# Second part of the weight low-half split moved from GpSimd to the Vector engine for most stream steps

A Trainium2 kernel in raw Bass, reviewed for correctness before it was run.

## The reference

~~~python
import math
import jax
import jax.numpy as jnp
from jax import lax
import numpy as np
D_MODEL = 1024
BATCH = 1
SEQ = 256
DEPTH = 2
N_EVEN = (DEPTH + 1) // 2
N_ODD = DEPTH // 2
D_HYENA = D_MODEL // 2
HYENA_ORDER = 2
SHORT_CONV = 3
FILTER_EMB = 33
FILTER_ORDER = 64
DECAY_FAST_PCT = 0.3
DECAY_SLOW_PCT = 1.5
DECAY_TARGET = 1e-2
HEAD_DIM = 64
N_Q_HEADS = (D_MODEL - D_HYENA) // HEAD_DIM
N_KV_HEADS = 2
WINDOW = 128
BLOCK = 128
D_IN0 = (HYENA_ORDER + 1) * D_HYENA + (N_Q_HEADS + 2 * N_KV_HEADS) * HEAD_DIM
RWKV_HEAD = 64
RWKV_HEADS = D_MODEL // RWKV_HEAD
LORA_W = 64
LORA_A = 64
LORA_G = 160
GN_EPS = 64e-5
D_FF = 2816
NORM_EPS = 1e-6
kernel_name = 'hybrid_hyena_swa_rwkv7_macaron_encoder'
def rms_norm(x, g, eps=NORM_EPS):
    xf = x.astype(jnp.float32)
    y = xf * lax.rsqrt(jnp.mean(xf * xf, axis=-1, keepdims=True) + eps)
    return (y * g.astype(jnp.float32)).astype(x.dtype)
def swiglu(x, w_gate, w_up, w_down):
    return (jax.nn.silu(x @ w_gate) * (x @ w_up)) @ w_down
def alibi_slopes(n_heads):
    return 2.0 ** (-8.0 * jnp.arange(1, n_heads + 1, dtype=jnp.float32) / n_heads)
def hyena_filter(L, f1_w, f1_b, f2_w, f2_b, f3_w, f3_b, f4_w, sin_freq):
    f32 = jnp.float32
    pos = jnp.arange(L, dtype=f32)
    t = pos / max(L - 1, 1)
    bands = (FILTER_EMB - 1) // 2
    freqs = jnp.linspace(1e-4, bands - 1, bands, dtype=f32)
    ang = (2.0 * math.pi / L) * pos[:, None] * freqs[None, :]
    z = jnp.concatenate([t[:, None], jnp.cos(ang), -jnp.sin(ang)], axis=-1)
    freq = sin_freq.astype(f32)
    hf = jnp.sin(freq * (z @ f1_w.astype(f32) + f1_b.astype(f32)))
    hf = jnp.sin(freq * (hf @ f2_w.astype(f32) + f2_b.astype(f32)))
    hf = jnp.sin(freq * (hf @ f3_w.astype(f32) + f3_b.astype(f32)))
    hf = hf @ f4_w.astype(f32)
    deltas = jnp.abs(jnp.linspace(math.log(DECAY_TARGET) / DECAY_SLOW_PCT,
                                  math.log(DECAY_TARGET) / DECAY_FAST_PCT, D_HYENA, dtype=f32))
    window = jnp.exp(-t[:, None] * deltas[None, :])
    h_f = hf[:, :D_HYENA] * window
    h_b = hf[:, D_HYENA:] * window
    filt = jnp.concatenate([h_f[:1] + h_b[:1], h_f[1:], jnp.zeros((1, D_HYENA), f32), h_b[:0:-1]], axis=0)
    return filt / jnp.sum(jnp.abs(filt), axis=0, keepdims=True)
def hyena_mixer(u, conv_w, conv_b, f1_w, f1_b, f2_w, f2_b, f3_w, f3_b, f4_w, sin_freq, hy_bias):
    B, L, _ = u.shape
    up = jnp.pad(u, ((0, 0), (1, 1), (0, 0)))
    uc = up[:, :-2] * conv_w[0] + up[:, 1:-1] * conv_w[1] + up[:, 2:] * conv_w[2] + conv_b
    x0, x1, v = jnp.split(uc, HYENA_ORDER + 1, axis=-1)
    z = (v * x1).astype(jnp.float32)
    filt = hyena_filter(L, f1_w, f1_b, f2_w, f2_b, f3_w, f3_b, f4_w, sin_freq)
    n = 2 * L
    conv = jnp.fft.irfft(jnp.fft.rfft(z, n=n, axis=1) * jnp.fft.rfft(filt, n=n, axis=0)[None], n=n, axis=1)[:, :L]
    y = conv + z * hy_bias.astype(jnp.float32)
    return y.astype(u.dtype) * x0
def windowed_gqa(q, k, v, q_gain, k_gain, sink):
    f32 = jnp.float32
    B, L, Hq, D = q.shape
    G = Hq // N_KV_HEADS
    nb = L // BLOCK
    q = rms_norm(q, q_gain)
    k = rms_norm(k, k_gain)
    qb = q.reshape(B, nb, BLOCK, N_KV_HEADS, G, D)
    def band(t):
        tp = jnp.pad(t, ((0, 0), (BLOCK, BLOCK), (0, 0), (0, 0))).reshape(B, nb + 2, BLOCK, N_KV_HEADS, D)
        return jnp.concatenate([tp[:, :-2], tp[:, 1:-1], tp[:, 2:]], axis=2)
    kb, vb = band(k), band(v)
    s = jnp.einsum('bnqhgd,bnshd->bnhgqs', qb, kb).astype(f32) * (D ** -0.5)
    kpos = jnp.arange(3 * BLOCK) - BLOCK
    dist = jnp.arange(BLOCK)[:, None] - kpos[None, :]
    key_abs = jnp.arange(nb)[:, None] * BLOCK + kpos[None, :]
    valid = (jnp.abs(dist) <= WINDOW)[None] & ((key_abs >= 0) & (key_abs < L))[:, None, :]
    slopes = alibi_slopes(Hq).reshape(N_KV_HEADS, G)
    s = s - slopes[:, :, None, None] * jnp.abs(dist).astype(f32)
    s = jnp.where(valid[None, :, None, None], s, -1e30)
    sink_l = sink.astype(f32).reshape(N_KV_HEADS, G)[None, None, :, :, None, None]
    m = jnp.maximum(jnp.max(s, axis=-1, keepdims=True), sink_l)
    p = jnp.exp(s - m)
    p = p / (jnp.sum(p, axis=-1, keepdims=True) + jnp.exp(sink_l - m))
    o = jnp.einsum('bnhgqs,bnshd->bnqhgd', p.astype(vb.dtype), vb)
    return o.reshape(B, L, Hq * D)
def hyena_attention_mixer(h, w_in, conv_w, conv_b, f1_w, f1_b, f2_w, f2_b, f3_w, f3_b, f4_w,
                          sin_freq, hy_bias, q_gain, k_gain, sink, w_out):
    B, L, _ = h.shape
    u = h @ w_in
    n_hy = (HYENA_ORDER + 1) * D_HYENA
    n_q = N_Q_HEADS * HEAD_DIM
    n_kv = N_KV_HEADS * HEAD_DIM
    u_hy, q, k, v = jnp.split(u, [n_hy, n_hy + n_q, n_hy + n_q + n_kv], axis=-1)
    y_hy = hyena_mixer(u_hy, conv_w, conv_b, f1_w, f1_b, f2_w, f2_b, f3_w, f3_b, f4_w, sin_freq, hy_bias)
    y_at = windowed_gqa(q.reshape(B, L, N_Q_HEADS, HEAD_DIM), k.reshape(B, L, N_KV_HEADS, HEAD_DIM),
                        v.reshape(B, L, N_KV_HEADS, HEAD_DIM), q_gain, k_gain, sink)
    return jnp.concatenate([y_hy, y_at], axis=-1) @ w_out
def rwkv7_bidir_mixer(h, mu, w_r, w_k, w_v, w_o, w0, w1, w2, a0, a1, a2, g1, g2,
                      k_k, k_a, r_k, ln_w, ln_b):
    f32 = jnp.float32
    B, L, C = h.shape
    H, N = RWKV_HEADS, RWKV_HEAD
    hp = jnp.pad(h, ((0, 0), (1, 1), (0, 0)))
    xx = 0.5 * (hp[:, :-2] + hp[:, 2:]) - h
    xr, xw, xk, xv, xa, xg = (h + xx * mu[i] for i in range(6))
    r = (xr @ w_r).astype(f32)
    k = (xk @ w_k).astype(f32)
    v = (xv @ w_v).astype(f32)
    g = jax.nn.sigmoid(xg @ g1) @ g2
    lw = jnp.einsum('zblr,zrc->zblc', jnp.tanh(jnp.einsum('blc,zcr->zblr', xw, w1)), w2).astype(f32)
    w_log = -jax.nn.softplus(-(w0.astype(f32)[:, None, None, :] + lw)) - 0.5
    decay = jnp.exp(-jnp.exp(w_log))
    la = jnp.einsum('zblr,zrc->zblc', jnp.einsum('blc,zcr->zblr', xa, a1), a2).astype(f32)
    a = jax.nn.sigmoid(a0.astype(f32)[:, None, None, :] + la)
    kk = (k * k_k.astype(f32)).reshape(B, L, H, N)
    kk = (kk / jnp.maximum(jnp.linalg.norm(kk, axis=-1, keepdims=True), 1e-12)).reshape(B, L, C)
    k_dir = k[None] * (1.0 + (a - 1.0) * k_a.astype(f32))
    b_dir = kk[None] * a
    def time_major(t2):
        t2 = jnp.stack([t2[0], t2[1][:, ::-1]])
        return t2.reshape(2, B, L, H, N).transpose(2, 0, 1, 3, 4)
    def shared(t):
        return time_major(jnp.stack([t, t]))
    def step(S, inp):
        r_t, w_t, k_t, v_t, a_t, b_t = inp
        sa = jnp.einsum('zbhvk,zbhk->zbhv', S, a_t)
        S = S * w_t[..., None, :] + sa[..., :, None] * b_t[..., None, :] + v_t[..., :, None] * k_t[..., None, :]
        return S, jnp.einsum('zbhvk,zbhk->zbhv', S, r_t)
    xs = (shared(r), time_major(decay), time_major(k_dir), shared(v), shared(-kk), time_major(b_dir))
    _, ys = lax.scan(step, jnp.zeros((2, B, H, N, N), f32), xs)
    ys = ys.transpose(1, 2, 0, 3, 4)
    y = ys[0] + ys[1][:, ::-1]
    mean = jnp.mean(y, axis=-1, keepdims=True)
    var = jnp.mean(jnp.square(y - mean), axis=-1, keepdims=True)
    y = ((y - mean) * lax.rsqrt(var + GN_EPS)).reshape(B, L, C) * ln_w.astype(f32) + ln_b.astype(f32)
    k_bonus = 0.5 * (k_dir[0] + k_dir[1])
    bonus = jnp.sum((r * k_bonus * r_k.astype(f32).reshape(C)).reshape(B, L, H, N), axis=-1, keepdims=True) * v.reshape(B, L, H, N)
    y = y + bonus.reshape(B, L, C)
    return (y.astype(h.dtype) * g) @ w_o
def setup_inputs(seed: int = 0) -> dict:
    key = jax.random.key(seed)
    ks = iter(jax.random.split(key, 64))
    f32 = jnp.float32
    C, F = D_MODEL, D_FF
    def nrm(shape, scale):
        return scale * jax.random.normal(next(ks), shape, f32)
    def gain(shape):
        return 1.0 + 0.02 * jax.random.normal(next(ks), shape, f32)
    def unif(shape, lo, hi):
        return jax.random.uniform(next(ks), shape, f32, lo, hi)
    n_hy = (HYENA_ORDER + 1) * D_HYENA
    inp = {}
    inp['x'] = nrm((BATCH, SEQ, C), 1.0)
    inp['ffn1_norm'] = gain((DEPTH, C))
    inp['ffn1_wg'] = nrm((DEPTH, C, F), C ** -0.5)
    inp['ffn1_wu'] = nrm((DEPTH, C, F), C ** -0.5)
    inp['ffn1_wd'] = nrm((DEPTH, F, C), F ** -0.5)
    inp['mix_norm'] = gain((DEPTH, C))
    inp['ffn2_norm'] = gain((DEPTH, C))
    inp['ffn2_wg'] = nrm((DEPTH, C, F), C ** -0.5)
    inp['ffn2_wu'] = nrm((DEPTH, C, F), C ** -0.5)
    inp['ffn2_wd'] = nrm((DEPTH, F, C), F ** -0.5)
    inp['ab_w_in'] = nrm((N_EVEN, C, D_IN0), C ** -0.5)
    inp['ab_conv_w'] = nrm((N_EVEN, SHORT_CONV, n_hy), SHORT_CONV ** -0.5)
    inp['ab_conv_b'] = nrm((N_EVEN, n_hy), 0.02)
    inp['hy_f1_w'] = nrm((N_EVEN, FILTER_EMB, FILTER_ORDER), FILTER_EMB ** -0.5)
    inp['hy_f1_b'] = nrm((N_EVEN, FILTER_ORDER), 0.1)
    inp['hy_f2_w'] = nrm((N_EVEN, FILTER_ORDER, FILTER_ORDER), FILTER_ORDER ** -0.5)
    inp['hy_f2_b'] = nrm((N_EVEN, FILTER_ORDER), 0.1)
    inp['hy_f3_w'] = nrm((N_EVEN, FILTER_ORDER, FILTER_ORDER), FILTER_ORDER ** -0.5)
    inp['hy_f3_b'] = nrm((N_EVEN, FILTER_ORDER), 0.1)
    inp['hy_f4_w'] = nrm((N_EVEN, FILTER_ORDER, 2 * D_HYENA), FILTER_ORDER ** -0.5)
    inp['hy_sin_freq'] = gain((N_EVEN, FILTER_ORDER))
    inp['hy_bias'] = nrm((N_EVEN, D_HYENA), 1.0)
    inp['attn_q_norm'] = gain((N_EVEN, HEAD_DIM))
    inp['attn_k_norm'] = gain((N_EVEN, HEAD_DIM))
    inp['attn_sink'] = nrm((N_EVEN, N_Q_HEADS), 0.5)
    inp['ab_w_out'] = nrm((N_EVEN, C, C), C ** -0.5)
    inp['rw_mu'] = unif((N_ODD, 6, C), 0.0, 1.0)
    inp['rw_w_r'] = nrm((N_ODD, C, C), C ** -0.5)
    inp['rw_w_k'] = nrm((N_ODD, C, C), C ** -0.5)
    inp['rw_w_v'] = nrm((N_ODD, C, C), C ** -0.5)
    inp['rw_w_o'] = nrm((N_ODD, C, C), C ** -0.5)
    inp['rw_w0'] = unif((N_ODD, 2, C), -6.5, -1.5)
    inp['rw_w1'] = nrm((N_ODD, 2, C, LORA_W), C ** -0.5)
    inp['rw_w2'] = nrm((N_ODD, 2, LORA_W, C), 0.1 * LORA_W ** -0.5)
    inp['rw_a0'] = nrm((N_ODD, 2, C), 0.1)
    inp['rw_a1'] = nrm((N_ODD, 2, C, LORA_A), C ** -0.5)
    inp['rw_a2'] = nrm((N_ODD, 2, LORA_A, C), 0.1 * LORA_A ** -0.5)
    inp['rw_g1'] = nrm((N_ODD, C, LORA_G), C ** -0.5)
    inp['rw_g2'] = nrm((N_ODD, LORA_G, C), LORA_G ** -0.5)
    inp['rw_k_k'] = 0.85 + nrm((N_ODD, C), 0.02)
    inp['rw_k_a'] = gain((N_ODD, C))
    inp['rw_r_k'] = nrm((N_ODD, RWKV_HEADS, RWKV_HEAD), 0.1)
    inp['rw_ln_w'] = gain((N_ODD, C))
    inp['rw_ln_b'] = nrm((N_ODD, C), 0.02)
    return inp
def reference(x, ffn1_norm, ffn1_wg, ffn1_wu, ffn1_wd, mix_norm, ffn2_norm, ffn2_wg, ffn2_wu, ffn2_wd,
              ab_w_in, ab_conv_w, ab_conv_b, hy_f1_w, hy_f1_b, hy_f2_w, hy_f2_b, hy_f3_w, hy_f3_b,
              hy_f4_w, hy_sin_freq, hy_bias, attn_q_norm, attn_k_norm, attn_sink, ab_w_out,
              rw_mu, rw_w_r, rw_w_k, rw_w_v, rw_w_o, rw_w0, rw_w1, rw_w2, rw_a0, rw_a1, rw_a2,
              rw_g1, rw_g2, rw_k_k, rw_k_a, rw_r_k, rw_ln_w, rw_ln_b):
    for layer in range(DEPTH):
        x = x + 0.5 * swiglu(rms_norm(x, ffn1_norm[layer]), ffn1_wg[layer], ffn1_wu[layer], ffn1_wd[layer])
        h = rms_norm(x, mix_norm[layer])
        j = layer // 2
        if layer % 2 == 0:
            x = x + hyena_attention_mixer(h, ab_w_in[j], ab_conv_w[j], ab_conv_b[j], hy_f1_w[j], hy_f1_b[j],
                                          hy_f2_w[j], hy_f2_b[j], hy_f3_w[j], hy_f3_b[j], hy_f4_w[j],
                                          hy_sin_freq[j], hy_bias[j], attn_q_norm[j], attn_k_norm[j],
                                          attn_sink[j], ab_w_out[j])
        else:
            x = x + rwkv7_bidir_mixer(h, rw_mu[j], rw_w_r[j], rw_w_k[j], rw_w_v[j], rw_w_o[j], rw_w0[j],
                                      rw_w1[j], rw_w2[j], rw_a0[j], rw_a1[j], rw_a2[j], rw_g1[j], rw_g2[j],
                                      rw_k_k[j], rw_k_a[j], rw_r_k[j], rw_ln_w[j], rw_ln_b[j])
        x = x + 0.5 * swiglu(rms_norm(x, ffn2_norm[layer]), ffn2_wg[layer], ffn2_wu[layer], ffn2_wd[layer])
    return x
_drawn_inputs = setup_inputs
def setup_inputs(seed=0):
    import zlib
    import numpy as np
    out = dict(_drawn_inputs(seed))
    spreads = {}
    factors = {'ffn1_norm': 3.711,
     'ffn2_norm': 5.498,
     'hy_f1_b': 4.045,
     'hy_f2_b': 3.692,
     'hy_f3_b': 2.864,
     'hy_sin_freq': 8.0,
     'attn_q_norm': 8.0,
     'attn_k_norm': 8.0,
     'attn_sink': 8.0,
     'rw_w1': 22.18,
     'rw_w2': 8.0,
     'rw_a0': 3.636,
     'rw_a1': 4.308,
     'rw_a2': 4.324,
     'rw_k_k': 58.552,
     'rw_k_a': 28.126,
     'rw_ln_w': 57.64,
     'rw_ln_b': 60.104,
     'ab_conv_b': 6.253}
    for name, (base, spread) in spreads.items():
        noise = np.random.default_rng([zlib.crc32(name.encode()), seed]).standard_normal(out[name].shape)
        drawn = base * np.exp(spread * noise) if base else spread * noise
        out[name] = jnp.asarray(drawn.astype(out[name].dtype))
    for name, factor in factors.items():
        out[name] = (out[name] * factor).astype(out[name].dtype)
    return out
~~~

## The kernel before

This version passed the check below.

Parts that the change does not touch are left out, as marked.

~~~python
import math
from contextlib import ExitStack
import numpy as np
import concourse.bass as bass
from concourse import mybir
P = 128
C = 1024
L = 256
CT = C // P
F = 2816
FT = F // P
HT = 4
NQ, NKV, HD = 8, 2, 64
LORA_G = 160
CH = 64
NCH = L // CH
NU = 2 * NCH
BLK = CT * P
FILTER_EMB, FILTER_ORDER = 33, 64
DECAY = math.exp(-0.5)
FFN_STEPS = FT + 1
IN_STEPS, OUT_STEPS, RKV_STEPS, O_STEPS = 6, 3, 10, 4
IN_ORDER = [16, 12, 13, 14, 15, 17, 4, 8, 5, 9, 6, 10, 7, 11, 0, 1, 2, 3]
MIX1_ORDER = "k0 k1 k2 k3 k4 k5 k6 k7 r0 r1 r2 l0 r3 r4 l1 r5 r6 l2 r7 v0 l3 v1 v2 x0 v3 v4 x1 v5 v6 v7".split()
S_FFN = [0, 0, 0, 0]
S_FFN[0] = 0
S_IN = FFN_STEPS
S_OUT = S_IN + IN_STEPS
S_FFN[1] = S_OUT + OUT_STEPS
S_FFN[2] = S_FFN[1] + FFN_STEPS
S_RKV = S_FFN[2] + FFN_STEPS
S_O = S_RKV + RKV_STEPS
S_FFN[3] = S_O + O_STEPS
STEPS = S_FFN[3] + FFN_STEPS
def blocks_in(s):
    for s0 in S_FFN:
        if s == s0:
            return 2
        if s == s0 + FT:
            return 1
    return {S_OUT + 2: 2, S_O + 3: 1}.get(s, 3)
_names = [("ffn1_norm", 2 * CT), ("mix_norm", 2 * CT), ("ffn2_norm", 2 * CT), ("conv_w", 3 * 12), ("conv_b", 12),
          ("hy_bias", HT), ("mu", 6 * CT), ("w0", 2 * CT), ("a0", 2 * CT), ("k_k", CT), ("k_a", CT), ("r_k", CT),
          ("ln_w", CT), ("ln_b", CT), ("q_gain", 1), ("k_gain", 1), ("sink", NQ), ("f_b", 3), ("freq", 1)]
COL = {}
# ... lines 46 to 49 left out
NPAR = _at
LEVELS = [2, 4, 8, 16, 32]
ARENA = 18390
_cn = [("ones", P), ("ident", P), ("istack", CH), ("blockones", P), ("sel", CT * 16), ("selt", CT * P), ("perm", P),
       ("first", 2 * CH), ("first_incl", 2 * P), ("strict_incl", 2 * P), ("level", len(LEVELS) * 2 * CH), ("reset", L)]
CC = {}
# ... lines 56 to 59 left out
NCONST = _at
_hn = [("cos", 2 * L), ("sin", 2 * L), ("icos", 2 * L), ("isin", 2 * L), ("dist", 2 * L), ("window", 2 * 512),
       ("feat", L)]
HC = {}
# ... lines 64 to 67 left out
NHC = _at
NFW = 3 * FILTER_ORDER + 2 * 512
def build(nc, io):
    fp32 = mybir.dt.float32
    f32r = mybir.dt.float32r
    ALU = mybir.AluOpType
    ACT = mybir.ActivationFunctionType
    AX = mybir.AxisListType
    xT, stream, par_d, const_d, hconst_d, fw_d, out = io
    ctx = ExitStack()
    with ctx:
        def sb(name, shape, dt=fp32):
            return ctx.enter_context(nc.sbuf_tensor(name, shape, dt))
        def sem(name):
            return ctx.enter_context(nc.semaphore(name))
        X = sb("X", [P, CT, L])
        h_offset = nc.sbuf_base
        HX = sb("HX", [P, CT, 2, L], f32r)
        HH, HL = HX[:, :, 0, :], HX[:, :, 1, :]
        XSQ = sb("XSQ", [P, CT, L])
        raw = sb("raw", [P, 2, 3 * BLK])
        w_offset = nc.sbuf_base
        WH = sb("WH", [P, 2, 3 * BLK], f32r)
        WL = sb("WL", [P, 2, 3 * BLK], f32r)
        p_offset = nc.sbuf_base
        PH = sb("PH", [P, 2, L], f32r)
        PL = sb("PL", [P, 2, L], f32r)
# ... lines 95 to 104 left out
        gu_bank = ctx.enter_context(nc.psum_tensor("gu_bank", [P, 2, 2, 512], fp32))
        bank = [gu_bank[:, i // 2, i % 2, :] for i in range(4)]
        bank += [ctx.enter_context(nc.psum_tensor(f"bank{i}", [P, 512], fp32))[:, :] for i in range(4, 8)]
        GU = bank[0:2]
        ST = bank[2]
        FST = bank[7]
        DN = bank[4:8]
# ... lines 112 to 116 left out
        raw_full = [sem("raw_full0"), sem("raw_full1")]
        hi_ready, hi_last = sem("hi_ready"), sem("hi_last")
        lo_ready, lo_last = sem("lo_ready"), sem("lo_last")
        gx_ready = sem("gx_ready")
        gsum_ready = sem("gsum_ready")
# ... lines 122 to 128 left out
        rstd_ready = sem("rstd_ready")
        gs_ready = sem("gs_ready")
        sg_ready = sem("sg_ready")
        prod_ready = sem("prod_ready")
        ph_ready = sem("ph_ready")
        pl_ready = sem("pl_ready")
        x_ready = sem("x_ready")
        stored = sem("stored")
        block = ctx.enter_context(nc.Block())
        def parts(s):
            n = blocks_in(s) if isinstance(s, int) else 3
            return ((n - 1) * BLK, n * BLK) if n > 1 else (BLK // 2, BLK)
        def split_hi(act, s, slot=None, uses=None):
            slot = s % 2 if slot is None else slot
            cut, end = parts(s)
            act.wait_ge(raw_full[slot], 16 * (s // 2 + 1) if uses is None else uses)
            act.wait_ge(blocks_done, 3 * s - 3) if not (isinstance(s, int) and s < 2) else None
            nc.scalar.activation(WH[:, slot, :cut], raw[:, slot, :cut], ACT.Copy).then_inc(hi_ready, 1)
            nc.scalar.activation(WH[:, slot, cut:end], raw[:, slot, cut:end], ACT.Copy).then_inc(hi_last, 1)
        def split_lo(dve, s, slot=None):
            slot = s % 2 if slot is None else slot
            cut, _ = parts(s)
            dve.wait_ge(hi_ready, s + 1)
            nc.vector.tensor_tensor(WL[:, slot, :cut], raw[:, slot, :cut],
                                    WH[:, slot, :cut].bitcast(fp32), ALU.subtract).then_inc(lo_ready, 1)
        def split_last(pool, s, slot=None):
            slot = s % 2 if slot is None else slot
            cut, end = parts(s)
            pool.wait_ge(hi_last, s + 1)
            nc.gpsimd.tensor_tensor(WL[:, slot, cut:end], raw[:, slot, cut:end],
                                    WH[:, slot, cut:end].bitcast(fp32), ALU.subtract).then_inc(lo_last, 1)
        def pool_ffn(pool, s0):
            p0 = s0 % 2
            split_last(pool, s0)
            split_last(pool, s0 + 1)
            with pool.Fori(0, (FT - 2) // 2) as i:
                for u in range(2):
                    split_last(pool, s0 + 2 * i + (2 + u), slot=(p0 + u) % 2)
            split_last(pool, s0 + FT)
        def next_hi(act, s):
            if s < STEPS:
                split_hi(act, s)
        def next_lo(dve, s):
            if s < STEPS:
                split_lo(dve, s)
        def wait_block(pe, s, b):
            if b == 0:
                pe.wait_ge(lo_ready, s + 1)
            if b == blocks_in(s) - 1:
                pe.wait_ge(lo_last, s + 1)
        def three(out_ap, lo_off, slot, xh, xl, start, stop, rows=slice(0, P), m=P, **kw):
            wh = WH[rows, slot, lo_off:lo_off + m]
            wl = WL[rows, slot, lo_off:lo_off + m]
            nc.tensor.matmul(out_ap, wh, xh, start=start, stop=False, **kw)
            nc.tensor.matmul(out_ap, wh, xl, start=False, stop=False, **kw)
            return nc.tensor.matmul(out_ap, wl, xh, start=False, stop=stop, **kw)
        def project(out_ap, slot, b, inp=None, wait=None):
            xh, xl = inp if inp is not None else (HH, HL)
            for k in range(CT):
                if wait is not None:
# ... lines 189 to 191 left out
        def project_both(out, slot, b, wait=None):
            for k in range(CT):
                if wait is not None:
                    wait(k)
                w = b * BLK + k * P
                nc.tensor.matmul(out[:, :], WH[:, slot, w:w + P], HX[:, k, :, :].rearrange("p i t -> p (i t)"),
                                 start=k == 0, stop=False)
                last = nc.tensor.matmul(out[:, L:2 * L], WL[:, slot, w:w + P], HH[:, k, :], start=False, stop=k == CT - 1)
            return last
        def pe_down(pe, slot, b, par_, first, last=False):
# ... lines 202 to 209 left out
        def pe_ffn(pe, n, s0, q0):
            p0 = s0 % 2
            h0 = NORM_TILES[n]
            pe.wait_ge(lo_ready, s0 + 1)
            def wait_h(k):
                pe.wait_ge(hl_ready, h0 + k + 1)
            project_both(bank[0], p0, 0, wait=wait_h).then_inc(blocks_done, 1)
            pe.wait_ge(lo_last, s0 + 1)
            project_both(bank[1], p0, 1).then_inc(blocks_done, 1)
            if n == 0:
                pe.wait_ge(ones_full, 16)
# ... lines 221 to 223 left out
            def step(s, f, slot, first=False):
                pe.wait_ge(lo_ready, s + 1)
                if not (isinstance(f, int) and f < 2):
                    pe.wait_ge(gsum_ready, q0 + f - 1)
                o = (slot - p0) % 2
                project_both(bank[2 * o], slot, 0).then_inc(blocks_done, 1)
                project_both(bank[2 * o + 1], slot, 1).then_inc(blocks_done, 1)
                pe.wait_ge(lo_last, s + 1)
                pe.wait_ge(pl_ready, q0 + f)
                if n == 0 and first:
                    pe.wait_ge(flt_h, 1)
                pe_down(pe, slot, 2, (slot - p0 + 1) % 2, first)
            step(s0 + 1, 1, (p0 + 1) % 2, first=True)
            with pe.Fori(0, (FT - 2) // 2) as i:
                for u in range(2):
                    f = 2 * i + (2 + u)
                    step(s0 + f, f, (p0 + u) % 2)
            pe.wait_ge(lo_ready, s0 + FT + 1)
            pe.wait_ge(lo_last, s0 + FT + 1)
            pe.wait_ge(pl_ready, q0 + FT)
            pe_down(pe, (s0 + FT) % 2, 0, (FT - 1) % 2, False, last=True)
# ... lines 245 to 269 left out
        def dve_norm_in(dve, n, gain):
            for k in range(CT):
                dve.wait_ge(hh_ready, NORM_TILES[n] + k + 1)
                nc.vector.scalar_tensor_tensor(out=HL[:, k, :], in0=X[:, k, :], scalar=pcol(gain[0], gain[1] + k),
                                               in1=HH[:, k, :].bitcast(fp32), op0=ALU.mult, op1=ALU.subtract)\
                    .then_inc(hl_ready, 1)
        def act_root(act, n, st_wait):
# ... lines 277 to 283 left out
        def act_ffn(act, n, s0, q0):
            p0 = s0 % 2
            next_hi(act, s0 + 1)
            if n == 0:
# ... lines 288 to 297 left out
            if n == 0:
                act_filter_out(act)
            with act.Fori(0, (FT - 2) // 2) as i:
                for u in range(2):
                    s = s0 + 2 * i + (2 + u)
# ... lines 303 to 347 left out
        NORM_TILES = [0, CT, 2 * CT, 3 * CT, None, 4 * CT]
# ... lines 349 to 357 left out
        HRI = place(4 * 512).rearrange("p (i k c) -> p i k c", i=2, k=2)
        TM = XSQ[:, :, :].rearrange("p k t -> p (k t)").rearrange("p (i c) -> p i c", i=4)
        U3 = place(4 * (L + 2)).rearrange("p (m t) -> p m t", t=L + 2)
        UQ = place(6 * L).rearrange("p (m t) -> p m t", t=L)
        UC = place(12 * L).rearrange("p (m t) -> p m t", t=L)
        YRI = [a[:, n:n + 4, :].rearrange("p m t -> p (m t)").rearrange("p (k c) -> p k c", k=2) for a, n in ((UQ, 0), (UC, 4))]
        ZT = place(2 * 512).rearrange("p (a c) -> p a c", a=2)
        QN = place(4 * L).rearrange("p (m t) -> p m t", t=L)
        KN = place(2 * L).rearrange("p (m t) -> p m t", t=L)
        PT = place(2 * 512).rearrange("p (o b q) -> p o b q", o=2, b=2)
# ... lines 368 to 370 left out
        AH, AL = hx2[:, :, 0, :], hx2[:, :, 1, :]
        at[0] = HC["window"]
        SC = place(2 * 512).rearrange("p (o a k) -> p o a k", o=2, a=2)
        EX = place(2 * 512).rearrange("p (o a k) -> p o a k", o=2, a=2)
        VT = place(2 * P).rearrange("p (a c) -> p a c", a=2)
        assert at[0] <= NHC + NFW
        at[0] = NHC + NFW + 4 * 512
        HFB = place(4 * 512).rearrange("p (i a c) -> p i a c", i=2, a=2)
        ABS = place(4 * 512).rearrange("p (i a c) -> p i a c", i=2, a=2)
        HSD = place(4 * 512).rearrange("p (i a c) -> p i a c", i=2, a=2)
        FARG = place(3 * L).rearrange("p (i t) -> p i t", i=3)
        FHID = place(3 * L).rearrange("p (i t) -> p i t", i=3)
        RN = sg[0:16, :, :]
# ... lines 384 to 396 left out
        FO = FILTER_ORDER
        INV2PI = 1.0 / (2.0 * math.pi)
        ROUND = 1.5 * 2.0 ** 23
        PI2 = [6.28125, float(np.float32(2 * math.pi - 6.28125))]
        PI2.append(2 * math.pi - PI2[0] - PI2[1])
        SLOPES = [2.0 ** (-8.0 * (h + 1) / NQ) for h in range(NQ)]
# ... lines 403 to 511 left out
        def dve_filter_window(dve, own):
# ... lines 513 to 522 left out
            nc.vector.tensor_tensor(HSD[:, 0, :, :], HFB[:, 0, :, :], HFB[:, 1, :, :], ALU.add)
            nc.vector.tensor_tensor(HSD[:, 1, :, :], HFB[:, 0, :, :], HFB[:, 1, :, :], ALU.subtract).then_inc(flt_sum, 1)
            dve.wait_ge(flt_mm, 5)
            nc.vector.reciprocal(hy_rnorm, bank[3][:, 0:HT]).then_inc(flt_rn, 1)
        def dve_filter_out(dve, own):
            dve.wait_ge(flt_mm, 6)
            own(nc.vector.memset(U3[:, :, 0:1], 0.0))
            own(nc.vector.memset(U3[:, :, L + 1:L + 2], 0.0))
        UB = [GU[0], GU[1], bank[3]]
        BCAST = [bank[4], bank[4], bank[5], bank[5], bank[6]]
        SPEC = [[bank[6], bank[7]], [bank[4], bank[5]]]
        OUTB = [bank[3], bank[0], bank[1], bank[2]]
        def half(b, m):
            return b[:, (m % 2) * L:(m % 2) * L + L]
        def pe_mix0(pe):
# ... lines 538 to 604 left out
            def spectrum(k):
                pe.wait_ge(zt_ready, HT)
                for i in range(2):
                    for a in range(2):
# ... lines 609 to 634 left out
            def out(k, m):
                b = (0 if k >= HT else 4) + m // 2
                xh, xl = (AH[:, k - HT, :], AL[:, k - HT, :]) if k >= HT else (HH[:, k, :], HL[:, k, :])
                return three(half(OUTB[m // 2], m), b % 3 * BLK + (m % 2 * HT + k % HT) * P, (S_OUT + b // 3) % 2, xh, xl,
                             k == HT and m % 2 == 0, k == HT - 1, skip_group_check=True)
            wait_block(pe, S_OUT, 0)
            wait_block(pe, S_OUT, 2)
            pe.wait_ge(zt_ready, HT)
            pe.wait_ge(u_ready, 18)
            for k in range(HT, CT):
                pe.wait_ge(mix_hl, k - HT + 1)
                for m in range(6):
                    last = out(k, m)
# ... lines 648 to 650 left out
            for c in range(HT):
# ... lines 652 to 654 left out
                last.then_inc(yi_done, 1)
            wait_block(pe, S_OUT + 1, 0)
            for k in range(HT, CT):
                for m in (6, 7):
                    last = out(k, m)
            last.then_inc(blocks_done, 1)
            wait_block(pe, S_OUT + 1, 2)
            wait_block(pe, S_OUT + 2, 0)
            wait_block(pe, S_OUT + 2, 1)
            for ks, ms in (((0,), range(8)), ((1,), range(8)), ((2, 3), range(4)), ((2, 3), range(4, 8))):
                for k in ks:
                    pe.wait_ge(mix_hl, HT + k + 1)
                    for m in ms:
                        last = out(k, m)
# ... lines 669 to 677 left out
        def act_mix0(act):
            A = nc.scalar.activation
# ... lines 680 to 734 left out
        def dve_mix0(dve, own):
# ... lines 736 to 743 left out
            def evacuate(j):
                dve.wait_ge(blocks_done, 3 * S_IN + j + 1)
                m = IN_ORDER[j]
                dst = U3[:, (j - 6) % 4, 1:L + 1] if m < 12 else UQ[:, m - 12, :]
# ... lines 748 to 791 left out
            def values(t):
                dve.wait_ge(mix_hh, t + 1)
                tt(AL[:, t, :], bank[2][:, 0:L], AH[:, t, :].bitcast(fp32), ALU.subtract).then_inc(mix_hl, 1)
            def times_filter(k):
                dve.wait_ge(zf_done, k + 1)
# ... lines 797 to 832 left out
            for c in range(HT):
                if c >= 2:
                    dve.wait_ge(mix_hh, HT + c - 1)
                y = ymix[:, c % 2, :]
                own(ts(y, UC[:, 8 + c, :], pcol("hy_bias", c), None, ALU.mult))
# ... lines 838 to 846 left out
        R, K, V = (place(CT * L) for _ in range(3))
        LW = place(2 * CT * L)
        ag_at = at[0]
        AG = place(2 * CT * L)
        XT = LW[:, 0:4 * 3 * L].rearrange("p (j i t) -> p j i t", i=3, t=L)
        TH = nc.alloc_sbuf_tensor_at("triple_hi", [P, 4, 3, L], f32r, offset=arena_offset + 4 * ag_at)
        TL = [nc.alloc_sbuf_tensor_at(f"triple_lo{n}", [P, 2, 3, L], f32r,
                                      offset=arena_offset + 4 * (r_at + 2 * n * CT * L)) for n in range(2)]
        h_at = at[0]
        H = place(CT * (L + 2)).rearrange("p (k t) -> p k t", t=L + 2)
        XX = XSQ
        xi = work[:, :, :, :].rearrange("p i o t -> p (i o) t")
        GS = xi[:, 4:6, :]
        KSQ = scan2[:, CT * L:2 * CT * L].rearrange("p (j t) -> p j t", t=L)
        at[0] = h_at
        KK = place(CT * L + 16)[:, 0:CT * L]
        CI = place(2 * L)
        HID = CI.rearrange("p (i t) -> p i t", i=2)
# ... lines 865 to 879 left out
        CE = splace(2 * L, front)
        AR = [per_unit(NU, 2 * CH, pools).rearrange("p u (i t) -> p u i t", i=2) for pools in (front, fixed)]
        BQ = pair(NU, 2 * CH)
        AQ, KTK, BTK = pair(), pair(), pair()
        VTK = pair(NCH)
        QF = per_unit(pools=fixed)
        RCH, UCH, SCH0, SCH1 = (per_unit(2, pools=fixed) for _ in range(4))
        SCH = (SCH0, SCH1)
        BB, KD = ([splace(2 * L, front), splace(2 * L)] for _ in range(2))
        TQ = splace(2 * NU * CH).rearrange("p (z i c s) -> p z i c s", z=2, i=2, c=NCH)
        ABD = splace(NU * CH).rearrange("p (z c s) -> p z c s", z=2, c=NCH)
        zpools = [[scan3, 4 * L, 0]] + odd + fixed
        XL = [splace(NU * CH).rearrange("p (z c s) -> p z c s", z=2, c=NCH) for _ in LEVELS]
        ZB = [splace(NU * CH, zpools).rearrange("p (z c s) -> p z c s", z=2, c=NCH) for _ in LEVELS[:-1]]
        ZB.append(splace(NU * CH // 2, zpools).rearrange("p (z c s) -> p z c s", z=2, c=NCH))
        VC = per_unit(NCH, pools=front)
        E2, E3 = (splace(2 * L, front) for _ in range(2))
        E1, KAT = CE, E2
        TMPK = splace(L, front)
        RB = TMPK
        etot = [small[:, 40:48], small[:, 48:56]]
        omk = small[:, 24:24 + CT]
        GH, GL = sb("GH", [P, 2, L], f32r), sb("GL", [P, 2, L], f32r)
# ... lines 903 to 933 left out
        SINGLES, TRIPLES = (2, 0, 3), (1, 4, 5)
        SLOT = [MIX1_ORDER.index(f"{n}{k}") for n in "krv" for k in range(CT)]
        LSLOT = [MIX1_ORDER.index(f"l{k}") for k in range(4)]
        WINDOW = {2: (6, 7, 8), 3: (9, 10), 4: (11, 12), 5: (13, 14), 6: (15, 16), 7: (17, 18), 8: (19, 20), 9: (21, 22, 23)}
        KB, RB4, VB = bank[4:8], bank[0:4], [bank[6], bank[7], bank[0], bank[1]]
        LB, XB = bank[4:6], bank[2:6]
# ... lines 940 to 1106 left out
        ZBANK, DBANK, BQBANK = (bank[0], bank[3]), (bank[1], bank[2]), (bank[5], bank[7])
# ... lines 1108 to 1195 left out
        def act_etot(act, t, p):
            A = nc.scalar.activation
# ... lines 1198 to 1249 left out
        def dve_prefix(dve, own, t):
            tt, z2 = nc.vector.tensor_tensor, slice(L, 2 * L)
            if not (isinstance(t, int) and t == 0):
                dve.wait_ge(e_ready, 4 * t)
                dve.wait_ge(al_ready, 2 * t)
# ... lines 1255 to 1257 left out
            own.settle()
            own(tt(CE[:, 0:L], CI[:, 0:L], tile_of(LW, t, 0), ALU.subtract))
            p1 = CE[:, z2].rearrange("p (c t) -> p c t", c=NCH)
            own(nc.vector.tensor_copy(small[:, 32:36], p1[:, :, CH - 1]))
            own.settle()
            own(tt(p1, small[:, 32:36].rearrange("p (c o) -> p c o", o=1).broadcast_to([P, NCH, CH]), p1, ALU.subtract))
            own.settle()
            tt(CI[:, z2], CE[:, z2], tile_of(LW, t, 1), ALU.add).then_inc(c_ready, 1)
        def dve_kb(dve, own, t, p):
            tt = nc.vector.tensor_tensor
            dve.wait_ge(ka_ready, t + 1)
            if not (isinstance(t, int) and t < 2):
                dve.wait_ge(tr_done, 3 * t - 3)
            for z in range(2):
# ... lines 1272 to 1345 left out
                        tt(tq, tq, DBANK[z][:, 0:L].rearrange("p (i k b) -> p i k b", i=2, b=b), ALU.add).then_inc(t_ready, 1)
                    else:
                        tt(side(QF[:, z * NCH:(z + 1) * NCH, :].rearrange("p u s -> p (u s)"), n, late(z)),
                           side(TQ[:, z, 1].rearrange("p c s -> p (c s)"), n, late(z)),
                           DBANK[z][:, P:L].rearrange("p (k b) -> p k b", b=b), ALU.add).then_inc(t_ready, 1)
                if ahead and n == 0:
                    dve_prefix(dve, own, t + 1)
                if ahead and n == 1:
                    dve_kb(dve, own, t + 1, q)
                if n == 3:
                    if chunks:
                        dve_yt(dve, t - 1)
                    if ahead:
                        dve_alpha(dve, t + 1, q)
                    dve_bonus(dve, t)
                if ahead and n == 4:
                    dve_rb(dve, t + 1)
        def pool_mix0(pool):
            def gate(c):
                pool.wait_ge(cz_ready, 2 * c + 2)
                nc.gpsimd.tensor_tensor(UC[:, 8 + c, :], UC[:, 8 + c, :], UC[:, 4 + c, :], ALU.mult).then_inc(z_ready, 1)
            for s in range(4):
                split_last(pool, S_IN + s)
            gate(0)
            split_last(pool, S_IN + 4)
            gate(1)
            split_last(pool, S_IN + 5)
            gate(2)
            gate(3)
            for s in range(S_OUT, S_FFN[1]):
                split_last(pool, s)
        def pool_last(pool):
            pool.wait_ge(hi_ready, S_O + 2)
            pool.wait_ge(lo_ready, S_O + 1)
            slot = (S_O + 1) % 2
            cut, _ = parts(S_O + 1)
            nc.gpsimd.tensor_tensor(WL[:, slot, :cut], raw[:, slot, :cut], WH[:, slot, :cut].bitcast(fp32), ALU.subtract)\
                .then_inc(lo_ready, 1)
            for s in range(S_O + 1, S_FFN[3]):
                split_last(pool, s)
        def pool_operands(pool, t, p, part):
            g = nc.gpsimd.tensor_tensor
            if part == 0:
                pool.wait_ge(kd_ready, t + 1)
                pool.wait_ge(e_ready, 4 * t + 2)
                g(BB[p], BB[p], E3, ALU.mult).then_inc(be_ready, 1)
            else:
                if not (isinstance(t, int) and t == 0):
                    pool.wait_ge(bo_done, t)
                g(TMPK, KD[p][:, 0:L], KD[p][:, L:2 * L], ALU.add).then_inc(tm_ready, 1)
                pool.wait_ge(tm_ready, t + 1)
                g(KD[p], KD[p], E3, ALU.mult).then_inc(be_ready, 1)
# ... lines 1398 to 1407 left out
        def act_mix1(act):
            A, cp = nc.scalar.activation, ACT.Copy
            for k in range(2):
                act.wait_ge(x_ready, 10 + 2 * k)
                A(XSQ[:, 4 * k:4 * k + 4, :], X[:, 4 * k:4 * k + 4, :], ACT.Square).then_inc(sq_ready, 1)
            next_hi(act, S_RKV + 1)
            act_root(act, 4, (st_ready, 2))
            def hi(i):
# ... lines 1416 to 1446 left out
            for n in range(2, RKV_STEPS):
# ... lines 1448 to 1451 left out
                if n == 8:
                    hidden()
                next_hi(act, S_RKV + n)
                if n == 7:
                    act.wait_ge(blocks_done, past(SLOT[2 * CT - 1]))
# ... lines 1457 to 1482 left out
            act_etot(act, 0, 0)
            act.wait_ge(blocks_done, 3 * S_O)
            A(V[:, 4 * L:6 * L], VB[2][:, :], cp).then_inc(va_read, 1)
            A(V[:, 2 * L:4 * L], VB[1][:, :], cp).then_inc(va_read, 1)
            act.wait_ge(vd_read, 2)
            A(VC[:, :, :], tile_of(V, 0).rearrange("p (c s) -> p c s", c=NCH), cp).then_inc(vc_ready, 1)
            def act_step(t, p, c, a):
                act_tile(act, t, p, c, a)
                if not c:
                    next_hi(act, S_O)
            tiles(act_step)
            act.wait_ge(e_ready, 4 * CT)
            for i in range(NCH):
                act_s(act, CT - 1, 1, i)
                if i < 2:
                    act_squares_y(act, ((0, 1, 2, 3), (4, 5, 6))[i])
            next_hi(act, S_O + 1)
            act_groupnorm(act)
        def dve_mix1(dve, own):
            V_ = nc.vector
            tt, ts, stt = V_.tensor_tensor, V_.tensor_scalar, V_.scalar_tensor_tensor
            def low(n):
                s = S_RKV + n
                split_lo(dve, s)
                dve.wait_ge(hi_last, s + 1)
                dve.wait_ge(lo_last, s)
                cut, end = parts(s)
                tt(WL[:, s % 2, cut:end], raw[:, s % 2, cut:end], WH[:, s % 2, cut:end].bitcast(fp32), ALU.subtract)\
                    .then_inc(lo_last, 1)
            def normed(k):
                own(stt(out=H[:, k, 1:L + 1], in0=X[:, k, :], scalar=pcol("mix_norm", CT + k), in1=rstd[:, :],
                        op0=ALU.mult, op1=ALU.mult))
                own.settle()
                own(tt(XX[:, k, :], H[:, k, 0:L], H[:, k, 2:L + 2], ALU.add))
            def shifted(k):
                own.settle()
                own(stt(out=XX[:, k, :], in0=XX[:, k, :], scalar=0.5, in1=H[:, k, 1:L + 1], op0=ALU.mult, op1=ALU.subtract))
                own.settle()
            def mix(i):
                k = i % CT
                if i >= 4:
                    dve.wait_ge(mx_hl, i - 3)
                stt(out=xi[:, i % 4, :], in0=XX[:, k, :], scalar=pcol("mu", SINGLES[i // CT] * CT + k), in1=H[:, k, 1:L + 1],
                    op0=ALU.mult, op1=ALU.add).then_inc(xi_ready, 1)
            def lo(i):
                dve.wait_ge(mx_hh, i + 1)
                tt(HL[:, i % 4, :], xi[:, i % 4, :], HH[:, i % 4, :].bitcast(fp32), ALU.subtract).then_inc(mx_hl, 1)
            def mix_triple(j):
                if j >= 4:
                    dve.wait_ge(xt_hl, j - 3)
# ... lines 1533 to 1535 left out
            def lo_triple(j):
                dve.wait_ge(xt_hh, j + 1)
                tt(TL[j // 2 % 2][:, j % 2, :, :], XT[:, j % 4, :, :], TH[:, j % 4, :, :].bitcast(fp32), ALU.subtract)\
                    .then_inc(xt_hl, 1)
            low(1)
# ... lines 1541 to 1558 left out
            for n in range(2, RKV_STEPS):
# ... lines 1560 to 1567 left out
                if n == 8:
                    for i in range(2):
                        dve.wait_ge(lr_hi, i + 1)
                        tt(PL[:, i, :], HID[:, i, :], PH[:, i, :].bitcast(fp32), ALU.subtract).then_inc(lr_lo, 1)
                low(n)
                for i in WINDOW[n]:
# ... lines 1574 to 1582 left out
            dve.wait_ge(lr_hi, 3)
            tt(GL[:, :, :], GS[:, :, :], GH[:, :, :].bitcast(fp32), ALU.subtract).then_inc(lr_lo, 1)
            dve.wait_ge(k_read, 4)
            for j in range(CT):
# ... lines 1587 to 1595 left out
            dve_alpha(dve, 0, 0)
            dve.wait_ge(blocks_done, 3 * S_O)
            V_.tensor_copy(V[:, 6 * L:8 * L], VB[3][:, :]).then_inc(vd_read, 1)
            V_.tensor_copy(V[:, 0:2 * L], VB[0][:, :]).then_inc(vd_read, 1)
            dve_rb(dve, 0)
            dve.wait_ge(va_read, 2)
            def dve_step(t, p, c, a):
                dve_tile(dve, t, p, c, a, own)
                if not c:
                    next_lo(dve, S_O)
            tiles(dve_step)
            for i in range(NCH):
# ... lines 1608 to 1619 left out
        MB = [bank[0], bank[1], bank[2], bank[3]]
        OB = [bank[6], bank[7], bank[4], bank[5]]
        YSQ = LW[:, 0:CT * L].rearrange("p (j t) -> p j t", t=L)
# ... lines 1623 to 1652 left out
        def pe_groupnorm(pe):
            pe.wait_ge(lo_ready, S_O + 1)
            pe_gate(pe, (0, 1, 2, 3))
            pe_mean(pe, (CT - 1,))
# ... lines 1657 to 1665 left out
            spread_rstd(1)
            pe.wait_ge(lo_last, S_O + 1)
            pe.wait_ge(lo_ready, S_O + 2)
            pe.wait_ge(gn_root, 1)
            for k in range(CT):
# ... lines 1671 to 1690 left out
        def act_groupnorm(act):
            A = nc.scalar.activation
# ... lines 1693 to 1698 left out
            for j in range(CT):
                act_mixed(act, j, HT)
            for s in (2, 3, 4):
                next_hi(act, S_O + s)
        def dve_groupnorm(dve, own):
            tt, stt = nc.vector.tensor_tensor, nc.vector.scalar_tensor_tensor
            def gated(js):
                for j in js:
                    if j < CT - 2:
                        dve.wait_ge(g_done, 2 * (j // 2) + 2)
                    else:
                        dve.wait_ge(blocks_done, 3 * S_O + 2)
                    dve.wait_ge(gn_sq, j + 1)
                    dve.wait_ge(gn_af, j + 1)
# ... lines 1713 to 1734 left out
            for s in (2, 3, 4):
                next_lo(dve, S_O + s)
            for part, (js, done) in enumerate((((0, 1), 6), ((2,), 8), ((3,), 12))):
                dve.wait_ge(blocks_done, 3 * S_O + done)
                for j in js:
                    last = tt(X[:, 2 * j:2 * j + 2, :], OB[j][:, :].rearrange("p (a n) -> p a n", a=2),
# ... lines 1741 to 1743 left out
        def _(sp):
# ... lines 1745 to 1751 left out
            fetch(X[:, :, :], xT, x_full)
            sp.dma_start(raw[:, 0, 0:2 * BLK], stream[0, :, 0:2 * BLK]).then_inc(raw_full[0], 16)
            fetch(fw[:, 3 * FO:NFW], fw_d[:, 3 * FO:NFW], fw_full)
            fetch(*hpart("window", HC["feat"]), win_full)
            fetch(cst[:, 0:P], const_d[:, 0:P], ones_full)
            sp.dma_start(raw[:, 1, :], stream[1]).then_inc(raw_full[1], 16)
            fetch(*hpart("cos", HC["icos"]), dft_full)
            fetch(*hpart("icos", HC["window"]), rest_full)
            fetch(cst[:, P:NCONST], const_d[:, P:NCONST], rest_full)
            def load(s, u):
                sp.dma_start(raw[:, u, :], stream[s]).then_inc(raw_full[u], 16)
            for first, end in ((2, S_O + 1), (S_O + 1, STEPS)):
                if first == S_O + 1:
                    sp.wait_ge(t_ready, 12 * CT)
                    sp.wait_ge(qf_ready, 2 * CT)
                n = (end - first) // 2
                if n <= 0:
                    continue
                with sp.Fori(0, n) as i:
                    for u in range(2):
                        sp.wait_ge(lo_ready, 2 * i + (first - 1 + u))
                        sp.wait_ge(lo_last, 2 * i + (first - 1 + u))
                        load(2 * i + (first + u), (first + u) % 2)
                for s in range(first + 2 * n, end):
                    sp.wait_ge(lo_ready, s - 1)
                    sp.wait_ge(lo_last, s - 1)
                    load(s, s % 2)
            sp.wait_ge(x_ready, 3 * len(NORM_TILES))
# ... lines 1780 to 1792 left out
        def _(act):
            act.wait_ge(eps_ready, 1)
            nc.scalar.activation(small[:, 60:61], eps6[:, 0:1], ACT.Sin)
            act_filter_sin(act, 0)
            next_hi(act, 0)
            act_filter_sin(act, 1)
            act_norm_in(act, 0, ("ffn1_norm", 0))
            act_filter_sin(act, 2)
            act_squares(act)
            act_ffn(act, 0, S_FFN[0], 0)
            act_norm_in(act, 1, ("mix_norm", 0))
            act_mix0(act)
            next_hi(act, S_OUT + 3)
            act_norm_in(act, 2, ("ffn2_norm", 0))
            act_ffn(act, 2, S_FFN[1], FT)
            act_norm_in(act, 3, ("ffn1_norm", CT))
            act_ffn(act, 3, S_FFN[2], 2 * FT)
            act_mix1(act)
            act_norm_in(act, 5, ("ffn2_norm", CT))
            act_ffn(act, 5, S_FFN[3], 3 * FT)
        @block.gpsimd
        def _(pool):
            pool_ffn(pool, S_FFN[0])
            pool_mix0(pool)
            pool_ffn(pool, S_FFN[1])
            pool_ffn(pool, S_FFN[2])
            split_last(pool, S_RKV)
            for part in range(2):
                pool_operands(pool, 0, 0, part)
            pool.wait_ge(blocks_done, 3 * S_O)
            for zb in ZB[:-1]:
                last = nc.gpsimd.memset(zb, 0.0)
            last.then_inc(zb_clear, 1)
            def pool_step(t, p, c, a):
                pool_tile(pool, t, p, a)
                if not c:
                    split_last(pool, S_O)
            tiles(pool_step)
            pool_last(pool)
            pool_ffn(pool, S_FFN[3])
        @block.vector
        def _(dve):
            own = Own(dve, dve_own)
            nc.vector.memset(eps6[:, 0:1], 1e-6)
            nc.vector.memset(eps6[:, 1:2], 64e-5).then_inc(eps_ready, 1)
            dve.wait_ge(par_full, 16)
            dve_filter(dve, own)
            next_lo(dve, 0)
            dve_norm_in(dve, 0, ("ffn1_norm", 0))
            dve_ffn(dve, 0, S_FFN[0], 0)
            dve_residual(dve, S_FFN[0] + FT, 0.5)
            dve_norm_in(dve, 1, ("mix_norm", 0))
            dve_mix0(dve, own)
            next_lo(dve, S_OUT + 3)
            dve_out(dve, S_OUT)
            dve_norm_in(dve, 2, ("ffn2_norm", 0))
            dve_ffn(dve, 2, S_FFN[1], FT)
            dve_residual(dve, S_FFN[1] + FT, 0.5)
            dve_norm_in(dve, 3, ("ffn1_norm", CT))
            dve_ffn(dve, 3, S_FFN[2], 2 * FT)
            dve_residual(dve, S_FFN[2] + FT, 0.5)
# ... lines 1854 to 1857 left out
def _consts():
# ... lines 1859 to 1863 left out
    put("istack", np.tile(np.eye(CH), (2, 1)))
# ... lines 1865 to 1871 left out
    for z in range(2):
        pair = (t // 2 == s // 2) & ((t > s) if z == 0 else (t < s))
        before = (s < t) if z == 0 else (s > t)
        incl = np.tile((before | (s == t)).T * 1.0, (2, 1))
        put("first", np.tile(pair * 1.0, (2, 1)), z * CH)
        put("first_incl", np.concatenate([np.tile(pair.T * 1.0, (2, 1)), incl], 1), z * P)
        put("strict_incl", np.concatenate([np.tile(before.T * 1.0, (2, 1)), incl], 1), z * P)
        for n, b in enumerate(LEVELS):
            m = (t // (2 * b) == s // (2 * b)) & ((t // b > s // b) if z == 0 else (t // b < s // b))
            put("level", np.tile(m * 1.0, (2, 1)), (z * len(LEVELS) + n) * CH)
    put("reset", np.tile((np.arange(L) % CH != 0) * 1.0, (P, 1)))
# ... lines 1883 to 1905 left out
def _blocks(i):
# ... lines 1907 to 1917 left out
    def lay(s0, blocks):
        for k, b in enumerate(blocks):
            st[s0 + k // 3, :, k % 3] = b
    lay(S_IN, [col(i["ab_w_in"][0], m) for m in IN_ORDER])
    def halves(w, m, half):
        return np.concatenate([col(w, m + u).reshape(P, CT, P)[:, 4 * half:4 * half + 4] for u in range(2)], 1).reshape(P, BLK)
    lay(S_OUT, [halves(i["ab_w_out"][0], 2 * b, half) for half in (1, 0) for b in range(CT // 2)])
    both = lambda w: np.concatenate([w[0], w[1]], axis=-1)
    g1, g2 = i["rw_g1"][0], i["rw_g2"][0]
# ... lines 1927 to 1932 left out
    def mix1_block(name, k):
# ... lines 1934 to 1937 left out
        return i[f"rw_w_{name}"][0][k * P:(k + 1) * P]
    lay(S_RKV, [mix1_block(n[0], int(n[1])) for n in MIX1_ORDER])
    lay(S_O, [g2[:P], g2b] + [col(i["rw_w_o"][0], m) for m in range(CT)])
    return st.reshape(STEPS, P, 3 * BLK)
def _params(i):
# ... lines 1943 to 1953 left out
    c[:, COL["q_gain"]] = np.tile(i["attn_q_norm"][0], 2)
    c[:, COL["k_gain"]] = np.tile(i["attn_k_norm"][0], 2)
# ... lines 1956 to 1973 left out
def kernel(**inputs):
# ... lines 1975 to 1978 left out
    io = [nc.dram_tensor(n, a.shape, mybir.dt.float32, kind="ExternalInput").ap() for n, a in arrays.items()]
    io.append(nc.dram_tensor("out", (P, CT, L), mybir.dt.float32, kind="ExternalOutput").ap())
# ... lines 1981 to 1985 left out
~~~

## The change

Each streamed weight step is split into a rounded high part `WH` and a remainder `WL`. The remainder was computed in two pieces, for most steps the first on Vector (`lo_ready`) and the last on GpSimd (`lo_last`). The change lets `split_lo` compute both pieces on Vector, so the slower two-input GpSimd subtract leaves the FFN, input, output and r/k/v projections. GpSimd keeps the last piece only for steps `S_O` to `S_FFN[3] - 1`, where Vector is loaded by the recurrence and group norm. `pool_ffn` and the duplicated subtract in `low` go away.

~~~diff
--- before.py
+++ after.py
@@ -146,26 +146,23 @@
             nc.scalar.activation(WH[:, slot, :cut], raw[:, slot, :cut], ACT.Copy).then_inc(hi_ready, 1)
             nc.scalar.activation(WH[:, slot, cut:end], raw[:, slot, cut:end], ACT.Copy).then_inc(hi_last, 1)
         def split_lo(dve, s, slot=None):
             slot = s % 2 if slot is None else slot
-            cut, _ = parts(s)
+            cut, end = parts(s)
             dve.wait_ge(hi_ready, s + 1)
             nc.vector.tensor_tensor(WL[:, slot, :cut], raw[:, slot, :cut],
                                     WH[:, slot, :cut].bitcast(fp32), ALU.subtract).then_inc(lo_ready, 1)
+            if isinstance(s, int) and S_O <= s < S_FFN[3]:
+                return
+            dve.wait_ge(hi_last, s + 1)
+            nc.vector.tensor_tensor(WL[:, slot, cut:end], raw[:, slot, cut:end],
+                                    WH[:, slot, cut:end].bitcast(fp32), ALU.subtract).then_inc(lo_last, 1)
         def split_last(pool, s, slot=None):
             slot = s % 2 if slot is None else slot
             cut, end = parts(s)
             pool.wait_ge(hi_last, s + 1)
             nc.gpsimd.tensor_tensor(WL[:, slot, cut:end], raw[:, slot, cut:end],
                                     WH[:, slot, cut:end].bitcast(fp32), ALU.subtract).then_inc(lo_last, 1)
-        def pool_ffn(pool, s0):
-            p0 = s0 % 2
-            split_last(pool, s0)
-            split_last(pool, s0 + 1)
-            with pool.Fori(0, (FT - 2) // 2) as i:
-                for u in range(2):
-                    split_last(pool, s0 + 2 * i + (2 + u), slot=(p0 + u) % 2)
-            split_last(pool, s0 + FT)
         def next_hi(act, s):
             if s < STEPS:
                 split_hi(act, s)
         def next_lo(dve, s):
@@ -1363,18 +1360,10 @@
         def pool_mix0(pool):
             def gate(c):
                 pool.wait_ge(cz_ready, 2 * c + 2)
                 nc.gpsimd.tensor_tensor(UC[:, 8 + c, :], UC[:, 8 + c, :], UC[:, 4 + c, :], ALU.mult).then_inc(z_ready, 1)
-            for s in range(4):
-                split_last(pool, S_IN + s)
-            gate(0)
-            split_last(pool, S_IN + 4)
-            gate(1)
-            split_last(pool, S_IN + 5)
-            gate(2)
-            gate(3)
-            for s in range(S_OUT, S_FFN[1]):
-                split_last(pool, s)
+            for c in range(HT):
+                gate(c)
         def pool_last(pool):
             pool.wait_ge(hi_ready, S_O + 2)
             pool.wait_ge(lo_ready, S_O + 1)
             slot = (S_O + 1) % 2
@@ -1503,13 +1492,8 @@
             tt, ts, stt = V_.tensor_tensor, V_.tensor_scalar, V_.scalar_tensor_tensor
             def low(n):
                 s = S_RKV + n
                 split_lo(dve, s)
-                dve.wait_ge(hi_last, s + 1)
-                dve.wait_ge(lo_last, s)
-                cut, end = parts(s)
-                tt(WL[:, s % 2, cut:end], raw[:, s % 2, cut:end], WH[:, s % 2, cut:end].bitcast(fp32), ALU.subtract)\
-                    .then_inc(lo_last, 1)
             def normed(k):
                 own(stt(out=H[:, k, 1:L + 1], in0=X[:, k, :], scalar=pcol("mix_norm", CT + k), in1=rstd[:, :],
                         op0=ALU.mult, op1=ALU.mult))
                 own.settle()
@@ -1811,13 +1795,9 @@
             act_norm_in(act, 5, ("ffn2_norm", CT))
             act_ffn(act, 5, S_FFN[3], 3 * FT)
         @block.gpsimd
         def _(pool):
-            pool_ffn(pool, S_FFN[0])
             pool_mix0(pool)
-            pool_ffn(pool, S_FFN[1])
-            pool_ffn(pool, S_FFN[2])
-            split_last(pool, S_RKV)
             for part in range(2):
                 pool_operands(pool, 0, 0, part)
             pool.wait_ge(blocks_done, 3 * S_O)
             for zb in ZB[:-1]:
@@ -1828,9 +1808,8 @@
                 if not c:
                     split_last(pool, S_O)
             tiles(pool_step)
             pool_last(pool)
-            pool_ffn(pool, S_FFN[3])
         @block.vector
         def _(dve):
             own = Own(dve, dve_own)
             nc.vector.memset(eps6[:, 0:1], 1e-6)
~~~

## The check

The check is the build for the chip, then a run in the instruction-level simulator with its race detector on. The run must end, and the outputs must be finite and agree with the reference within bounds. The ways it can end:

A. it passes
B. a data race: two accesses to the same memory (SBUF, PSUM or DRAM) that nothing orders, a PSUM bank conflict among them
C. a semaphore race: a wait that different increments can meet, or an increment or clear that is not ordered with a wait and can change what the wait sees
D. deadlock or hang: instructions wait on each other for ever, whether the build finds the cycle, the simulator stops, or the run times out
E. NaN or inf turns up in an output or on the way
F. wrong values: finite, but they differ from the reference by more than the check allows
G. a read of memory that was never written or still holds another tile's data, or an access out of bounds
H. the build refuses the kernel: no space, an operand or instruction that the hardware rules do not allow, or a check of the builder such as low-precision accumulation
I. the chip stops the program with an error

## The review, before the run

The step numbers are `S_IN` = 23, `S_OUT` = 29, `S_FFN[1]` = 32, `S_FFN[2]` = 55, `S_RKV` = 78, `S_O` = 88, `S_FFN[3]` = 92 and `STEPS` = 115.

**Counts.** `lo_last` must rise once per step. Vector now covers 0..87 through `next_lo`, `split_lo` and `low`. GpSimd covers 88 in `pool_step` and 89..91 in `pool_last`. Vector covers 92..114. The early return `S_O <= s < S_FFN[3]` matches that set. Loop trips pass a non-int `s` and so take both pieces. No step is doubled or missed.

**Shapes.** `cut, end = parts(s)` gives the same slices as before, including the two-block and one-block steps. The arithmetic is identical, so numerics do not move.

**Deadlock.** The new `dve.wait_ge(hi_last, s + 1)` follows the wait on `hi_ready`. `split_hi` issues both activations back to back with no wait between them. No new cycle appears.

**WL reuse.** ACT waits `blocks_done >= 3*s - 3` before the high split, so the PE has finished step s-2 in that slot. Vector inherits this through `hi_ready` and `hi_last`. Safe.

**raw reuse.** SP waits for both `lo_ready` and `lo_last` at s-1 before loading step s. This is safe as long as the counts mean what they say.

**GpSimd's other work.** `gate(c)` still waits `cz_ready`. `pool_operands` waits `kd_ready` and `e_ready`. The `ZB` memsets wait `blocks_done`. Nothing relied on the removed subtracts.

**Handovers of `lo_last` between engines.** A count shared by two engines identifies a step only if no later step's increment can arrive first.

- The old `low` had `dve.wait_ge(lo_last, s)`, which ordered Vector's step 79 behind GpSimd's step 78. Vector now does both, so removing that wait is sound there.
- Vector 87 to GpSimd 88: GpSimd first waits `blocks_done >= 3 * S_O`. The PE cannot give that without having seen `lo_last` reach 88. Ordered.
- GpSimd 91 to Vector 92 is a new handover. `dve_groupnorm` runs `next_lo(dve, S_O + 4)`, which is step 92, and this now increments `lo_last`. Its only waits are `hi_ready >= 93` and `hi_last >= 93`.

The third handover can be traced backwards:

- ACT's `split_hi` for 92 waits `blocks_done >= 273`, which covers steps through 90 only.
- It also waits `raw_full`. SP loaded step 92 after `lo_last >= 91`, which covers GpSimd's work through step 90 only.
- Nothing shown makes Vector's increment for 92 follow GpSimd's `split_last(pool, 91)`.

Either increment can therefore raise `lo_last` from 91 to 92. Two waits depend on which one it was:

- The PE's wait for step 91 (`lo_last >= 92`) can pass on Vector's increment while GpSimd is still writing `WL[:, 1, 512:1024]`.
- SP's load of step 93 waits for the same 92 and overwrites `raw[:, 1]`, which GpSimd may still be reading.

The earlier code had no such gap, because GpSimd itself did 92 right after 91. On the typical timeline GpSimd finishes first, so values would probably be right, but the detector should reject the ambiguous count.

One thing could close the gap. The PE's output projection, which is not shown, might wait for step 91's `lo_last` before it signals the last block of step 90. Vector's residual waits of 6, 8 and 12 blocks fit a PE that signals block by block. In that case step 91 is awaited only after `blocks_done` reaches 273, and the gap stays open.

For comparison, `lo_ready` has a similar GpSimd 89 to Vector 90 handover. It is closed because the PE waits `lo_ready, S_O + 2` before finishing the last block of step 88, which ACT needs for step 90. No such line is visible for `lo_last`.

Least trusted place: `next_lo(dve, S_O + 4)` against `split_last(pool, S_O + 3)`. A `dve.wait_ge(lo_last, S_FFN[3])` before Vector's second subtract of step 92 would order them.

Chances: A 31%, B 6%, C 57%, D 3%, E 0.5%, F 1%, G 0.5%, H 0.5%, I 0.5%.

Forecast: C

## The result

The version failed with a semaphore race.

~~~text
SemaphoreRace: DVE (I-10676) increments semaphore 105:lo_last from 92 to 93 and is not ordered after SP (I-10799)'s wait for it >= 92, which can be met by Pool (I-8817) (incremented it to 92) and also by this update: on hardware the wait may pass after either.
~~~

## The repair

A later version passed the same check. Against the failing version:

~~~diff
--- before.py
+++ after.py
@@ -148,18 +148,20 @@
         def split_lo(dve, s, slot=None):
             slot = s % 2 if slot is None else slot
             cut, end = parts(s)
             dve.wait_ge(hi_ready, s + 1)
             nc.vector.tensor_tensor(WL[:, slot, :cut], raw[:, slot, :cut],
                                     WH[:, slot, :cut].bitcast(fp32), ALU.subtract).then_inc(lo_ready, 1)
             if isinstance(s, int) and S_O <= s < S_FFN[3]:
                 return
             dve.wait_ge(hi_last, s + 1)
+            if isinstance(s, int) and s == S_FFN[3]:
+                dve.wait_ge(lo_last, s)
             nc.vector.tensor_tensor(WL[:, slot, cut:end], raw[:, slot, cut:end],
                                     WH[:, slot, cut:end].bitcast(fp32), ALU.subtract).then_inc(lo_last, 1)
         def split_last(pool, s, slot=None):
             slot = s % 2 if slot is None else slot
             cut, end = parts(s)
             pool.wait_ge(hi_last, s + 1)
             nc.gpsimd.tensor_tensor(WL[:, slot, cut:end], raw[:, slot, cut:end],
                                     WH[:, slot, cut:end].bitcast(fp32), ALU.subtract).then_inc(lo_last, 1)
         def next_hi(act, s):
~~~

## Why

**The fault.** `lo_last` is one counter shared by two engines, and after the change one handover between them is unordered. Steps 0 to 91 give 92 increments, so the increment to 92 belongs to step 91 and the increment to 93 belongs to step 92.

Step 91 is `S_O + 3`. Vector returns early for it at `if isinstance(s, int) and S_O <= s < S_FFN[3]:`, so its last piece comes from `split_last(pool, s)` in `pool_last`. Step 92 is `S_FFN[3]`. Its last piece now comes from Vector, through `next_lo(dve, S_O + s)` with s = 4 in `dve_groupnorm`. Before the change GpSimd did both: `pool_last(pool)` was followed by `pool_ffn(pool, S_FFN[3])`, so program order kept them apart.

**The wait named.** In SP's second load loop `first` is 89. The wait on `lo_last` is for `2 * i + (first - 1 + u)`, which is 92 only at i = 2, u = 0. That trip loads step 93 into `raw[:, 1, :]`, the slot step 91 used. The wait is meant to say that GpSimd has finished reading step 91's last piece, `raw[:, 1, 512:1024]`.

**Why two increments can meet it.** For step 92 `split_lo` waits only for `hi_ready` and `hi_last` to reach 93. Behind those, ACT waits `blocks_done >= 273`, which covers steps through 90. It also waits for the step 92 load, which followed `lo_last >= 91`. No printed line orders Vector's increment after GpSimd's for step 91. If Vector's came first, it would itself raise the counter from 91 to 92 and release SP.

In the failing run the order was the harmless one: Pool raised the counter to 92 and DVE raised it to 93. The tool objects that nothing forces that order.

**The repair.** Only two lines changed:

- `if isinstance(s, int) and s == S_FFN[3]:`
- `dve.wait_ge(lo_last, s)`

Vector now waits for 92 before its own increment for step 92. That increment comes later in Vector's program order, so only GpSimd's step 91 can supply the 92nd count. SP's wait for 92 then implies that step 91 is done, although Vector's increment is still not ordered after SP's wait. This is a cure, not a silencing of the check.

The test limits the wait to the handover. Steps from 93 on follow in Vector's own order, and loop trips carry a non-int `s`.

The repair touches nothing else and the repaired version passed. So the handover from Vector's step 87 to GpSimd's step 88, with `pool.wait_ge(blocks_done, 3 * S_O)` before it, stood as written. So did the removal of the old `dve.wait_ge(lo_last, s)` from `low`, since Vector now does step 78 as well as step 79.

**Not settled.** The tensor engine's wait for step 91 is in lines left out, and the message names only SP's. Whether the wrong order would ever occur was not run.

## On a chip

Yes, if Vector's increment for step 92 ever landed before GpSimd's for step 91: SP could then start the DMA of step 93 into `raw[:, 1, :]` while GpSimd may still be reading it, and part of step 91's `WL` could be wrong. This rests on the code; in the simulated run Pool came first, so the harm was not seen. The Trainium skill's page "SBUF — State Buffer" says a Vector instruction with two SBUF inputs and a GpSimd instruction that reads SBUF exclude each other on a shared port, so GpSimd's subtract can be held back, but how often that would reverse the order is not shown.

## The review in hindsight

The review was right, in both cause and letter. The deciding step was to list every place where `lo_last` passes from one engine to the other and to ask of each what orders the two increments. That separated the closed handover (Vector 87 to GpSimd 88, through `blocks_done`) from the open one: "Nothing shown makes Vector's increment for 92 follow GpSimd's `split_last(pool, 91)`."

Working out the indirect paths with numbers (273 blocks cover steps through 90, `lo_last >= 91` covers GpSimd through 90) made that statement solid. The review also named the very wait the tool reported, SP's wait for 92 before loading step 93. The `dve.wait_ge(lo_last, S_FFN[3])` it proposed is the wait the repair adds.

The review left 31% on a pass. The one thing it named that could close the gap lies in tensor engine lines that are not printed, so a reserve was fair. It did list the tensor engine's wait for `lo_last >= 92` as a fact, though no printed line shows that wait: the helper `wait_block` is printed, but no call of it for step 91.

## What to carry to other kernels

When work that increments a shared counting semaphore moves from one engine to another, list each step at which the incrementing engine changes, and find the line that orders the last increment of the old engine before the first of the new one. Program order used to give that for nothing and disappears with the move. Correct totals are not enough: a wait for n identifies step n - 1 only if no later step's increment can arrive first. Here a wait for the count so far, placed on the new engine before its first increment, closed the handover; elsewhere, check that the earlier steps' increments alone can reach that count.
